# A change to a kernel

A Trainium2 kernel in Tile for eight cores. Each change is traced through the code before it is run; then its result is given, and at the end why.

## The inputs

From the reference program:

~~~python
D_MODEL = 2048
BATCH = 1
SEQ = 256
DEPTH = 1
ATTN_HEADS = 16
ATTN_HEAD_DIM = D_MODEL // ATTN_HEADS
ATTN_WIDTH = ATTN_HEADS * ATTN_HEAD_DIM
DILATED_PATTERNS = ((128, 1), (512, 4), (2048, 16))
ATTN_BLOCK = 128
SSM_EXPAND = 2
SSM_INNER = SSM_EXPAND * D_MODEL
SSM_HEAD_DIM = 64
SSM_HEADS = SSM_INNER // SSM_HEAD_DIM
SSM_GROUPS = 8
SSM_STATE = 128
SSM_CONV = 4
SSM_CHUNK = 128
SSM_CONV_DIM = SSM_INNER + 2 * SSM_GROUPS * SSM_STATE
RMS_EPS = 1e-6
IN_SIZES = (ATTN_WIDTH, ATTN_WIDTH, ATTN_WIDTH, ATTN_WIDTH,
            SSM_INNER, SSM_CONV_DIM, SSM_HEADS, D_MODEL, D_MODEL)
N_IN = 4 * ATTN_WIDTH + SSM_INNER + SSM_CONV_DIM + SSM_HEADS + 2 * D_MODEL
kernel_name = 'hybrid_dilated_attn_ssd_block'
_drawn_inputs = setup_float32
def setup_float32(seed: int = 0) -> dict:
    key = jax.random.key(0)
    ks = jax.random.split(key, 16)
    f32 = jnp.float32
    def dense(k, fan_in, fan_out):
        return jax.random.normal(k, (DEPTH, fan_in, fan_out), f32) * fan_in ** -0.5
    def gain(k, n):
        return 1.0 + 0.02 * jax.random.normal(k, (DEPTH, n), f32)
    x = jax.random.normal(ks[0], (BATCH, SEQ, D_MODEL), f32)
    norm_w = gain(ks[1], D_MODEL)
    w_in = dense(ks[2], D_MODEL, N_IN)
    conv_w = jax.random.normal(ks[3], (DEPTH, SSM_CONV, SSM_CONV_DIM), f32) * SSM_CONV ** -0.5
    conv_b = 0.01 * jax.random.normal(ks[4], (DEPTH, SSM_CONV_DIM), f32)
    u = jax.random.uniform(ks[5], (DEPTH, SSM_HEADS), f32)
    dt0 = jnp.exp(u * (math.log(0.1) - math.log(0.001)) + math.log(0.001))
    dt_bias = dt0 + jnp.log(-jnp.expm1(-dt0))
    a_log = jnp.log(jax.random.uniform(ks[6], (DEPTH, SSM_HEADS), f32, 1.0, 16.0))
    d_skip = gain(ks[7], SSM_HEADS)
    ssm_norm_w = gain(ks[8], SSM_INNER)
    w_attn_branch = dense(ks[9], ATTN_WIDTH, D_MODEL)
    w_ssm_branch = dense(ks[10], SSM_INNER, D_MODEL)
    w_out = dense(ks[11], D_MODEL, D_MODEL)
    final_norm_w = 1.0 + 0.02 * jax.random.normal(ks[12], (D_MODEL,), f32)
    return {'x': x, 'norm_w': norm_w, 'w_in': w_in, 'conv_w': conv_w, 'conv_b': conv_b,
            'dt_bias': dt_bias, 'a_log': a_log, 'd_skip': d_skip, 'ssm_norm_w': ssm_norm_w,
            'w_attn_branch': w_attn_branch, 'w_ssm_branch': w_ssm_branch, 'w_out': w_out,
            'final_norm_w': final_norm_w}
def setup_float32(seed=0):
    import zlib
    import numpy as np
    out = dict(_drawn_inputs(seed))
    spreads = {}
    factors = {'norm_w': 3.446,
     'conv_b': 27.121,
     'd_skip': 64.0,
     'ssm_norm_w': 28.607,
     'final_norm_w': 8.424}
    for name, (base, spread) in spreads.items():
        noise = np.random.default_rng([zlib.crc32(name.encode()), seed]).standard_normal(out[name].shape)
        drawn = base * np.exp(spread * noise) if base else spread * noise
        out[name] = jnp.asarray(drawn.astype(out[name].dtype))
    for name, factor in factors.items():
        out[name] = (out[name] * factor).astype(out[name].dtype)
    return out
def setup_inputs():
    return {k: jnp.asarray(v).astype(jnp.bfloat16) for k, v in setup_float32(0).items()}
~~~

## The kernel

This version passes the check below.

~~~python
import math
import concourse.bass as bass
from concourse import mybir
BF = mybir.dt.bfloat16
F32 = mybir.dt.float32
I32 = mybir.dt.int32
AF = mybir.ActivationFunctionType
OP = mybir.AluOpType
AX = mybir.AxisListType
ALL = ("core_a", "core_b", "hbm")
EPS = 1e-6
NEG = -1.0e30
def input_shard_spec():
    return {
        "w_attn_branch": (None, None, ALL),
        "w_ssm_branch": (None, None, ALL),
        "w_out": (None, None, ALL),
        "dt_bias": (None, ALL),
        "a_log": (None, ALL),
        "d_skip": (None, ALL),
        "ssm_norm_w": (None, ALL),
        "final_norm_w": (ALL,),
    }
def bc(ap, dim, n):
    u = ap.unsqueeze(dim)
    shape = list(u.shape)
    shape[dim] = n
    return u.broadcast_to(shape)
def kernel(tc, ins, outs):
    nc = tc.nc
    V, A, G, T, SY = nc.vector, nc.scalar, nc.gpsimd, nc.tensor, nc.sync
    RG = [list(range(8))]
    pid = SY.partition_id()
    pida = A.partition_id()
    pidv = V.partition_id()
    w_in = ins["w_in"][0].rearrange("(k p) n -> p k n", p=128)
    x2 = ins["x"][0].rearrange("(t p) d -> p t d", p=128)
    out2 = outs[0][0].rearrange("(t p) d -> p t d", p=128)
    with tc.tile_pool(name="sb", bufs=1) as sb, \
            tc.tile_pool(name="wk", bufs=2) as wk, \
            tc.tile_pool(name="wp", bufs=8) as wp, \
            tc.tile_pool(name="pj", bufs=3, space=bass.MemoryType.PSUM) as pj, \
            tc.tile_pool(name="pt", bufs=2, space=bass.MemoryType.PSUM) as pt, \
            tc.tile_pool(name="pb", bufs=3, space=bass.MemoryType.PSUM) as pb:
        recv_y = sb.tile([128, 8, 1028], BF, name="recv_y")
        recv_a = sb.tile([128, 8, 512], BF, name="recv_a")
        recv_m = [sb.tile([128, 8, n], BF, name=f"recv_m{i}") for i, n in enumerate((256, 128, 128))]
        recv_f = [sb.tile([128, 8, 258], BF, name=f"recv_f{i}") for i in range(2)]
        x_sb = wp.tile([128, 2, 2048], BF, name="x_sb", tag="w")
        nwr = sb.tile([16, 128], BF, name="nwr")
        for t in range(2):
            for h in range(2):
                SY.dma_start(out=x_sb[:, t, h * 1024:(h + 1) * 1024], in_=x2[:, t, h * 1024:(h + 1) * 1024])
        A.dma_start(out=nwr[:], in_=ins["norm_w"][0].rearrange("(t p) -> t p", p=128))
        def load_w(name, off, mult, n):
            tiles = []
            for i in range(n // 256):
                t = wp.tile([128, 16, 256], BF, name=f"{name}{i}", tag="w")
                for h in range(2):
                    SY.dma_start(out=t[:, 8 * h:8 * h + 8],
                                 in_=w_in[:, 8 * h:8 * h + 8, bass.ds(pid * mult + off + 256 * i, 256)])
                tiles.append(t)
            return tiles
        w_xs = load_w("w_xs", 12288, 512, 512)
        rows = sb.tile([6, 6, 128], BF, name="rows")
        V.memset(rows[:], 0.0)
        cw = ins["conv_w"][0]
        cb = ins["conv_b"]
        A.dma_start(out=rows[0:4, 0:4], in_=cw[:, bass.ds(pida * 512, 512)].rearrange("k (t p) -> t k p", p=128))
        A.dma_start(out=rows[4:6, 0:4],
                    in_=cw[:, 4096:6144].rearrange("k (g c) -> g k c", g=2)[:, :, bass.ds(pida * 128, 128)])
        A.dma_start(out=rows[0:4, 4], in_=cb[0, bass.ds(pida * 512, 512)].rearrange("(t p) -> t p", p=128))
        A.dma_start(out=rows[4:6, 4], in_=cb[0, 4096:6144].rearrange("(g c) -> g c", g=2)[:, bass.ds(pida * 128, 128)])
        A.dma_start(out=rows[0:4, 5], in_=ins["ssm_norm_w"][0].rearrange("(t p) -> t p", p=128))
        hp = sb.tile([128, 3, 8], BF, name="hp")
        A.dma_start(out=hp[:, 0, :], in_=ins["dt_bias"][0].partition_broadcast(128))
        A.dma_start(out=hp[:, 1, :], in_=ins["a_log"][0].partition_broadcast(128))
        A.dma_start(out=hp[:, 2, :], in_=ins["d_skip"][0].partition_broadcast(128))
        w_zs = load_w("w_zsa", 8192, 512, 256)
        w_dt = sb.tile([128, 16, 8], BF, name="w_dt")
        SY.dma_start(out=w_dt[:], in_=w_in[:, :, bass.ds(pid * 8 + 18432, 8)])
        w_bc = wp.tile([128, 2, 16, 128], BF, name="w_bc", tag="w")
        SY.dma_start(out=w_bc[:, 0], in_=w_in[:, :, bass.ds(pid * 128 + 16384, 128)])
        SY.dma_start(out=w_bc[:, 1], in_=w_in[:, :, bass.ds(pid * 128 + 17408, 128)])
        w_zs += load_w("w_zsb", 8192 + 256, 512, 256)
        w_k = load_w("w_k", 2048, 256, 256)[0]
        w_q = load_w("w_q", 0, 256, 256)[0]
        w_za = load_w("w_za", 6144, 256, 256)[0]
        w_v = load_w("w_v", 4096, 256, 256)[0]
        w_ga = load_w("w_ga", 18496, 256, 256)[0]
        w_gs = load_w("w_gs", 20544, 256, 256)[0]
        fw = sb.tile([128, 256], BF, name="fw")
        A.dma_start(out=fw[:], in_=ins["final_norm_w"][:].partition_broadcast(128))
        xr = sb.tile([128, 2, 256], BF, name="xr")
        A.dma_start(out=xr[:], in_=x2[:, :, bass.ds(pida * 256, 256)])
        def load_b(name, src):
            tiles = []
            r = src.rearrange("(k p) n -> p k n", p=128)
            for i in range(r.shape[1] // 16):
                t = wp.tile([128, 16, 256], BF, name=f"{name}{i}", tag="w")
                for h in range(2):
                    SY.dma_start(out=t[:, 8 * h:8 * h + 8], in_=r[:, 16 * i + 8 * h:16 * i + 8 * h + 8])
                tiles.append(t)
            return tiles
        w_s = load_b("w_s", ins["w_ssm_branch"][0])
        w_a = load_b("w_a", ins["w_attn_branch"][0])[0]
        w_o = load_b("w_o", ins["w_out"][0])[0]
        ones_f = sb.tile([128, 128], F32, name="ones_f")
        V.memset(ones_f[:], 1.0)
        id_f = sb.tile([128, 128], F32, name="id_f")
        G.affine_select(out=id_f[:], in_=ones_f[:], pattern=[[-1, 128]], compare_op=OP.is_equal, fill=0.0,
                        base=0, channel_multiplier=1)
        id_b = sb.tile([128, 128], BF, name="id_b")
        V.tensor_copy(id_b[:], id_f[:])
        mhalf = sb.tile([128, 4], F32, name="mhalf")
        V.memset(mhalf[:], -0.5)
        ones_b = sb.tile([128, 1], BF, name="ones_b")
        V.memset(ones_b[:], 1.0)
        d_i = wk.tile([128, 256], I32, name="d_i", tag="f")
        G.iota(d_i[:], pattern=[[-1, 256]], base=128, channel_multiplier=1)
        slopes = sb.tile([128, 16], F32, name="slopes")
        for h in range(16):
            G.memset(slopes[:, h:h + 1], -(2.0 ** (-8.0 * (h + 1) / 16)))
        tri = sb.tile([128, 128], F32, name="tri")
        G.affine_select(out=tri[:], in_=ones_f[:], pattern=[[1, 128]], compare_op=OP.is_ge, fill=0.0,
                        base=0, channel_multiplier=-1)
        sel = sb.tile([72, 8, 128], BF, name="sel")
        V.memset(sel[:], 0.0)
        for b in range(3):
            n = 32 if b < 2 else 8
            G.affine_select(out=sel[32 * b:32 * b + n], in_=sel[32 * b:32 * b + n], pattern=[[-1, 8], [0, 128]],
                            compare_op=OP.not_equal, fill=1.0, base=0, channel_multiplier=1)
        act = sb.tile([72, 256], BF, name="act")
        V.memset(act[:], 0.0)
        with tc.collective(replica_groups=RG, sems=7,
                           shared_outs=[recv_y[:], recv_a[:]] + [r[:] for r in recv_m] + [r[:] for r in recv_f]) as cc:
            sem_y, sem_a = cc.sems[0:2]
            sem_m, sem_f = cc.sems[2:5], cc.sems[5:7]
            def bcast(dst, src, sem):
                return cc.remote_dma_broadcast_einops(dst, src, remote_sem=sem, repeat="R p f -> S p R f")
            nw_ps = pt.tile([128, 16], BF, name="nw_ps", tag="tp")
            T.transpose(nw_ps[:], nwr[:], id_b[0:16, 0:16])
            nw = sb.tile([128, 16], F32, name="nw")
            V.tensor_copy(nw[:], nw_ps[:])
            xT = sb.tile([128, 16, 256], BF, name="xT")
            ssx = sb.tile([128, 2, 2], F32, name="ssx")
            rx = sb.tile([128, 2], F32, name="rx")
            for t in range(2):
                ts = slice(t * 128, (t + 1) * 128)
                junk = wk.tile([128, 2048], BF, name="junk", tag="o_sb")
                A.activation(junk[:, 0:1024], x_sb[:, t, 0:1024], AF.Square, accum_out=ssx[:, t, 0:1])
                V.scalar_tensor_tensor(out=junk[:, 1024:2048], in0=x_sb[:, t, 1024:2048], scalar=1.0,
                                       in1=x_sb[:, t, 1024:2048], op0=OP.mult, op1=OP.mult,
                                       accum_out=ssx[:, t, 1:2])
                V.tensor_scalar(out=ssx[:, t], in0=ssx[:, t], scalar1=1.0 / 2048, scalar2=EPS / 2, op0=OP.mult,
                                op1=OP.add)
                V.tensor_tensor(out=ssx[:, t, 0:1], in0=ssx[:, t, 0:1], in1=ssx[:, t, 1:2], op=OP.add)
                G.tensor_tensor(out=rx[:, t:t + 1], in0=ssx[:, t, 0:1], in1=mhalf[:, 0:1], op=OP.pow)
                V.tensor_scalar(out=x_sb[:, t], in0=x_sb[:, t], scalar1=rx[:, t:t + 1], scalar2=None, op0=OP.mult)
                for g in range(2):
                    ps = pt.tile([128, 8, 128], BF, name="xt_ps", tag="tp")
                    for i in range(8):
                        k = 8 * g + i
                        T.transpose(ps[:, i], x_sb[:, t, k * 128:(k + 1) * 128], id_b[:])
                    if g == 0:
                        V.tensor_tensor(out=xT[:, 0:8, ts], in0=ps[:], in1=bc(nw[:, 0:8], 2, 128), op=OP.mult)
                    else:
                        for i in range(8):
                            A.activation(xT[:, 8 + i, ts], ps[:, i], AF.Copy, scale=nw[:, 8 + i:9 + i])
            def projT(ps, w, off, ts=slice(0, 256)):
                for k in range(16):
                    T.matmul(ps, lhsT=w[:, k, off:off + 128], rhs=xT[:, k, ts], start=(k == 0), stop=(k == 15))
            def proj2(w, name):
                ps = pj.tile([128, 2, 256], F32, name=name, tag="pj")
                for i in range(2):
                    projT(ps[:, i], w, i * 128)
                return ps
            prm_ps = pt.tile([128, 6, 6], BF, name="prm_ps", tag="tp")
            for k in range(6):
                T.transpose(prm_ps[:, k], rows[:, k], id_b[0:6, 0:6])
            prm = sb.tile([128, 6, 6], F32, name="prm")
            V.tensor_scalar(out=prm[:, 0:5], in0=prm_ps[:, 0:5], scalar1=0.5, scalar2=None, op0=OP.mult)
            V.tensor_copy(prm[:, 5], prm_ps[:, 5])
            hpf = sb.tile([128, 3, 8], F32, name="hpf")
            V.tensor_copy(hpf[:], hp[:])
            nega = sb.tile([128, 8], F32, name="nega")
            A.activation(nega[:], hpf[:, 1], AF.Exp)
            V.tensor_scalar(out=nega[:], in0=nega[:], scalar1=-1.0, scalar2=None, op0=OP.mult)
            dsk = sb.tile([128, 4], F32, name="dsk")
            V.tensor_copy(dsk[0:64], hpf[0:64, 2, 0:8:2])
            V.tensor_copy(dsk[64:128], hpf[64:128, 2, 1:8:2])
            xact = sb.tile([128, 6, 256], BF, name="xact")
            def conv_silu(i0, ps):
                uh = wk.tile([128, 2, 256], F32, name="uh")
                for u in range(2):
                    i = i0 + u
                    A.activation(uh[:, u], ps[:, u], AF.Identity, scale=prm[:, 3, i:i + 1], bias=prm[:, 4, i:i + 1])
                    for k in range(3):
                        sh = 3 - k
                        V.scalar_tensor_tensor(out=uh[:, u, sh:], in0=ps[:, u, 0:256 - sh],
                                               scalar=prm[:, k, i:i + 1], in1=uh[:, u, sh:], op0=OP.mult, op1=OP.add)
                th = wk.tile([128, 2, 256], F32, name="th")
                A.activation(th[:], uh[:], AF.Tanh)
                V.scalar_tensor_tensor(out=xact[:, i0:i0 + 2], in0=th[:], scalar=1.0, in1=uh[:], op0=OP.add,
                                       op1=OP.mult)
            def silu_x2(dst, ps):
                th = wk.tile([128, 2, 256], F32, name="th")
                A.activation(th[:], ps[:], AF.Tanh, scale=0.5)
                V.scalar_tensor_tensor(out=dst, in0=th[:], scalar=1.0, in1=ps[:], op0=OP.add, op1=OP.mult)
            ps = pj.tile([128, 2, 256], F32, name="ps_xs", tag="pj")
            for t in range(2):
                ts = slice(t * 128, (t + 1) * 128)
                for i in range(2):
                    projT(ps[:, i, ts], w_xs[0], i * 128, ts)
            conv_silu(0, ps)
            conv_silu(2, proj2(w_xs[1], "ps_xs"))
            zs = sb.tile([128, 4, 256], BF, name="zs")
            silu_x2(zs[:, 0:2], proj2(w_zs[0], "ps_zs"))
            dt_ps = pb.tile([128, 2, 8], F32, name="dt_ps", tag="pb")
            for t in range(2):
                for k in range(16):
                    T.matmul(dt_ps[:, t], lhsT=xT[:, k, t * 128:(t + 1) * 128], rhs=w_dt[:, k], start=(k == 0),
                             stop=(k == 15))
            dtv = sb.tile([128, 2, 8], F32, name="dtv")
            V.tensor_tensor(out=dtv[:], in0=dt_ps[:], in1=bc(hpf[:, 0], 1, 2), op=OP.add)
            ab = sb.tile([128, 2, 8], F32, name="ab")
            V.scalar_tensor_tensor(out=ab[:], in0=dtv[:], scalar=-1.0, in1=dtv[:], op0=OP.mult, op1=OP.min)
            A.activation(ab[:], ab[:], AF.Exp)
            A.activation(ab[:], ab[:], AF.Ln, bias=1.0)
            dts = sb.tile([128, 2, 8], F32, name="dts")
            V.scalar_tensor_tensor(out=dts[:], in0=dtv[:], scalar=0.0, in1=ab[:], op0=OP.max, op1=OP.add)
            da = sb.tile([128, 2, 8], F32, name="da")
            V.tensor_tensor(out=da[:], in0=dts[:], in1=bc(nega[:], 1, 2), op=OP.mult)
            ac_ps = pb.tile([128, 16], F32, name="ac_ps", tag="pb")
            T.matmul(ac_ps[:], lhsT=tri[:], rhs=da[:].rearrange("p a b -> p (a b)"), start=True, stop=True)
            acum = sb.tile([128, 2, 8], F32, name="acum")
            V.tensor_copy(acum[:].rearrange("p a b -> p (a b)"), ac_ps[:])
            at_ps = pb.tile([8, 256], F32, name="at_ps", tag="pb")
            for c in range(2):
                T.matmul(at_ps[:, c * 128:(c + 1) * 128], lhsT=da[:, c], rhs=tri[:], start=True, stop=True)
            res = sb.tile([8, 256], F32, name="res")
            res2 = sb.tile([8, 256], F32, name="res2")
            V.tensor_copy(act[0:8], at_ps[:])
            V.tensor_tensor(out=res[:], in0=at_ps[:], in1=act[0:8], op=OP.subtract)
            mid = sb.tile([8, 256], BF, name="mid")
            V.tensor_copy(mid[:], res[:])
            V.tensor_tensor(out=res2[:], in0=res[:], in1=mid[:], op=OP.subtract)
            A.copy(act[32:40], mid[:])
            A.copy(act[64:72], res2[:])
            psb = pj.tile([128, 2, 256], F32, name="ps_bc", tag="pj")
            for i in range(2):
                projT(psb[:, i], w_bc[:, i], 0)
            conv_silu(4, psb)
            xdt = sb.tile([128, 2, 512], BF, name="xdt")
            for t in range(2):
                ps = pt.tile([128, 512], BF, name="xs_ps", tag="tp")
                for i in range(4):
                    T.transpose(ps[:, i * 128:(i + 1) * 128], xact[:, i, t * 128:(t + 1) * 128], id_b[:])
                V.tensor_tensor(out=xdt[:, t].rearrange("p (j d) -> p j d", j=8),
                                in0=ps[:].rearrange("p (j d) -> p j d", j=8), in1=bc(dts[:, t], 2, 64), op=OP.mult)
            ps = pt.tile([128, 128], BF, name="b_ps", tag="tp")
            T.transpose(ps[:], xact[:, 4, 0:128], id_b[:])
            btok = sb.tile([128, 128], BF, name="btok")
            A.copy(btok[:], ps[:])
            gps = pb.tile([128, 2, 128], F32, name="g_ps", tag="pb")
            for c in range(2):
                T.matmul(gps[:, c], lhsT=xact[:, 4, c * 128:(c + 1) * 128], rhs=xact[:, 5, c * 128:(c + 1) * 128],
                         start=True, stop=True)
            gm = sb.tile([128, 2, 128], BF, name="gm")
            V.tensor_tensor(out=gm[:], in0=gps[:], in1=bc(tri[:], 1, 2), op=OP.mult)
            mt = sb.tile([128, 8, 2, 128], BF, name="mt")
            ctj = sb.tile([128, 8, 128], BF, name="ctj")
            wsx = sb.tile([128, 8], F32, name="wsx")
            for jj in range(4):
                bps = pb.tile([128, 2, 256], F32, name="bc_ps", tag="pb")
                for i in range(2):
                    T.matmul(bps[:, i], lhsT=sel[:, 2 * jj + i], rhs=act[:], start=True, stop=True)
                seg = wk.tile([128, 2, 2, 128], F32, name="seg")
                for i in range(2):
                    for c in range(2):
                        V.tensor_scalar(out=seg[:, i, c], in0=bps[:, i, c * 128:(c + 1) * 128],
                                        scalar1=acum[:, c, 2 * jj + i:2 * jj + i + 1], scalar2=0.0,
                                        op0=OP.subtract, op1=OP.min)
                eb = wk.tile([128, 2, 128], BF, name="eb")
                A.activation(eb[:], bps[:, :, 128:256], AF.Exp)
                es = wk.tile([128, 2, 2, 128], BF, name="es")
                A.activation(es[:], seg[:], AF.Exp)
                V.tensor_copy(wsx[:, 2 * jj:2 * jj + 2], es[:, :, 0, 127])
                V.tensor_tensor(out=mt[:, 2 * jj:2 * jj + 2], in0=es[:], in1=bc(gm[:], 1, 2), op=OP.mult)
                V.tensor_tensor(out=ctj[:, 2 * jj:2 * jj + 2], in0=eb[:], in1=bc(xact[:, 5, 128:256], 1, 2),
                                op=OP.mult)
            xw = sb.tile([128, 512], BF, name="xw")
            V.tensor_tensor(out=xw[:].rearrange("p (j d) -> p j d", j=8),
                            in0=xdt[:, 0].rearrange("p (j d) -> p j d", j=8), in1=bc(wsx[:], 2, 64), op=OP.mult)
            st_ps = pb.tile([128, 512], F32, name="st_ps", tag="pb")
            T.matmul(st_ps[:], lhsT=btok[:], rhs=xw[:], start=True, stop=True)
            state = sb.tile([128, 512], BF, name="state")
            A.copy(state[:], st_ps[:])
            silu_x2(zs[:, 2:4], proj2(w_zs[1], "ps_zs"))
            pay_y = sb.tile([128, 1028], BF, name="pay_y")
            ysq = sb.tile([128, 4, 256], BF, name="ysq")
            for g in range(2):
                yps = pb.tile([128, 2, 256], F32, name="y_ps", tag="pb")
                for i in range(2):
                    for hh in range(2):
                        j = 4 * g + 2 * i + hh
                        o = yps[hh * 64:hh * 64 + 64, i]
                        T.matmul(o[:, 0:128], lhsT=xdt[:, 0, j * 64:j * 64 + 64], rhs=mt[:, j, 0], start=True,
                                 stop=True)
                        T.matmul(o[:, 128:256], lhsT=xdt[:, 1, j * 64:j * 64 + 64], rhs=mt[:, j, 1], start=True,
                                 stop=False)
                        T.matmul(o[:, 128:256], lhsT=state[:, j * 64:j * 64 + 64], rhs=ctj[:, j], start=False,
                                 stop=True)
                yg = wk.tile([128, 2, 256], BF, name="yg")
                for i in range(2):
                    k = 2 * g + i
                    V.scalar_tensor_tensor(out=yg[:, i], in0=xact[:, k], scalar=dsk[:, k:k + 1], in1=yps[:, i],
                                           op0=OP.mult, op1=OP.add)
                V.tensor_tensor(out=yg[:], in0=yg[:], in1=zs[:, 2 * g:2 * g + 2], op=OP.mult)
                A.activation(ysq[:, 2 * g:2 * g + 2], yg[:], AF.Square)
                for i in range(2):
                    k = 2 * g + i
                    V.tensor_scalar(out=pay_y[:, k * 256:(k + 1) * 256], in0=yg[:, i], scalar1=prm[:, 5, k:k + 1],
                                    scalar2=None, op0=OP.mult)
            sq_ps = pb.tile([128, 2], F32, name="sq_ps", tag="pb")
            for t in range(2):
                for k in range(4):
                    T.matmul(sq_ps[:, t:t + 1], lhsT=ysq[:, k, t * 128:(t + 1) * 128], rhs=ones_b[:], start=(k == 0),
                             stop=(k == 3))
            V.tensor_copy(pay_y[:, 1024:1026], sq_ps[:])
            V.tensor_tensor(out=pay_y[:, 1026:1028], in0=sq_ps[:], in1=pay_y[:, 1024:1026], op=OP.subtract)
            inc_y = bcast(recv_y[:], pay_y[:], sem_y)
            d_f = wk.tile([128, 256], F32, name="d_f", tag="s")
            V.tensor_copy(d_f[:], d_i[:])
            m_i = wk.tile([128, 2, 256], I32, name="m_i", tag="seg")
            V.tensor_scalar(out=m_i[:, 0], in0=d_i[:], scalar1=3, scalar2=None, op0=OP.bitwise_and)
            V.tensor_scalar(out=m_i[:, 1], in0=d_i[:], scalar1=15, scalar2=None, op0=OP.bitwise_and)
            m_f = wk.tile([128, 2, 256], F32, name="m_f", tag="seg")
            V.tensor_copy(m_f[:], m_i[:])
            V.tensor_scalar(out=m_f[:], in0=m_f[:], scalar1=0.0, scalar2=None, op0=OP.is_equal)
            cnt = wk.tile([128, 256], F32, name="cnt", tag="ma")
            V.scalar_tensor_tensor(out=cnt[:], in0=d_f[:], scalar=128.0, in1=m_f[:, 0], op0=OP.is_le, op1=OP.add)
            V.tensor_tensor(out=cnt[:], in0=cnt[:], in1=m_f[:, 1], op=OP.add)
            lg = wk.tile([128, 256], F32, name="lg", tag="s")
            t0 = wk.tile([128, 256], F32, name="t0", tag="ms")
            V.tensor_scalar(out=lg[:], in0=cnt[:], scalar1=2.0, scalar2=math.log(2.0), op0=OP.is_ge, op1=OP.mult)
            V.tensor_scalar(out=t0[:], in0=cnt[:], scalar1=3.0, scalar2=math.log(1.5), op0=OP.is_ge, op1=OP.mult)
            V.tensor_tensor(out=lg[:], in0=lg[:], in1=t0[:], op=OP.add)
            V.tensor_scalar(out=t0[:], in0=cnt[:], scalar1=0.5, scalar2=NEG, op0=OP.is_lt, op1=OP.mult)
            V.tensor_tensor(out=lg[:], in0=lg[:], in1=t0[:], op=OP.add)
            V.tensor_scalar(out=t0[:], in0=d_f[:], scalar1=0.0, scalar2=NEG, op0=OP.is_lt, op1=OP.mult)
            V.tensor_tensor(out=lg[:], in0=lg[:], in1=t0[:], op=OP.add)
            slp = sb.tile([128, 2], F32, name="slp")
            V.tensor_copy(slp[:], slopes[:, bass.ds(pidv * 2, 2)])
            bias = sb.tile([128, 2, 256], F32, name="bias")
            for h in range(2):
                V.scalar_tensor_tensor(out=bias[:, h], in0=d_f[:], scalar=slp[:, h:h + 1], in1=lg[:], op0=OP.mult,
                                       op1=OP.add)
            kT = sb.tile([128, 2, 256], BF, name="kT")
            qT = sb.tile([128, 2, 256], BF, name="qT")
            for w, dst in ((w_k, kT), (w_q, qT)):
                A.copy(dst[:], proj2(w, "ps_qk")[:])
            za = sb.tile([128, 2, 256], BF, name="za")
            silu_x2(za[:], proj2(w_za, "ps_za"))
            vt = sb.tile([128, 2, 256], BF, name="vt")
            ps = pj.tile([128, 2, 256], F32, name="ps_v", tag="pj")
            for t in range(2):
                for k in range(16):
                    T.matmul(ps[:, t], lhsT=xT[:, k, t * 128:(t + 1) * 128], rhs=w_v[:, k], start=(k == 0),
                             stop=(k == 15))
            A.copy(vt[:], ps[:])
            scale = 128.0 ** -0.5
            pT = sb.tile([128, 2, 3, 128], BF, name="pT")
            ptp = pt.tile([128, 2, 3, 128], BF, name="p_ps", tag="tp")
            for qt in range(2):
                n = 128 * (qt + 1)
                sps = pb.tile([128, 2, n], F32, name="s_ps", tag="pb")
                for h in range(2):
                    T.matmul(sps[:, h], lhsT=qT[:, h, qt * 128:(qt + 1) * 128], rhs=kT[:, h, 0:n], start=True,
                             stop=True)
                s = wk.tile([128, 2, 256], F32, name="s")
                V.scalar_tensor_tensor(out=s[:, :, 0:n], in0=sps[:], scalar=scale, in1=bias[:, :, 256 - n:256],
                                       op0=OP.mult, op1=OP.add)
                mx = wk.tile([128, 2], F32, name="mx")
                V.tensor_reduce(out=mx[:], in_=s[:, :, 0:n], axis=AX.X, op=OP.max, negate=True)
                p = wk.tile([128, 2, 256], BF, name="p")
                sm = wk.tile([128, 2], F32, name="sm")
                for h in range(2):
                    A.activation(p[:, h, 0:n], s[:, h, 0:n], AF.Exp, bias=mx[:, h:h + 1], accum_out=sm[:, h:h + 1])
                V.reciprocal(sm[:], sm[:])
                for h in range(2):
                    V.tensor_scalar(out=p[:, h, 0:n], in0=p[:, h, 0:n], scalar1=sm[:, h:h + 1], scalar2=0.5,
                                    op0=OP.mult, op1=OP.mult)
                    for kt in range(qt + 1):
                        T.transpose(ptp[:, h, qt + kt], p[:, h, kt * 128:(kt + 1) * 128], id_b[:])
            V.tensor_copy(pT[:], ptp[:])
            ops = pb.tile([128, 2, 256], F32, name="o_ps", tag="pb")
            for h in range(2):
                e = slice(h * 128, (h + 1) * 128)
                T.matmul(ops[:, h, 0:128], lhsT=vt[:, 0, e], rhs=pT[:, h, 0], start=True, stop=True)
                T.matmul(ops[:, h, 128:256], lhsT=vt[:, 0, e], rhs=pT[:, h, 1], start=True, stop=False)
                T.matmul(ops[:, h, 128:256], lhsT=vt[:, 1, e], rhs=pT[:, h, 2], start=False, stop=True)
            pay_a = sb.tile([128, 512], BF, name="pay_a")
            V.tensor_tensor(out=pay_a[:].rearrange("p (h i) -> p h i", h=2), in0=ops[:], in1=za[:], op=OP.mult)
            inc_a = bcast(recv_a[:], pay_a[:], sem_a)
            gts = []
            for nm, w in (("ga", w_ga), ("gs", w_gs)):
                gt = sb.tile([128, 2, 256], F32, name=f"t_{nm}")
                A.activation(gt[:], proj2(w, "ps_g")[:], AF.Tanh, scale=0.5)
                gts.append(gt)
            cc.wait_inc(sem_y, inc_y, acquire=[recv_y[:]])
            cc.wait_inc(sem_a, inc_a, acquire=[recv_a[:]])
            ssy = sb.tile([128, 2], F32, name="ssy")
            V.tensor_reduce(out=ssy[:], in_=recv_y[:, :, 1024:1028].rearrange("p r (w t) -> p t r w", w=2),
                            axis=AX.XY, op=OP.add)
            V.tensor_scalar(out=ssy[:], in0=ssy[:], scalar1=1.0 / 4096, scalar2=4.0 * EPS, op0=OP.mult, op1=OP.add)
            ry = sb.tile([128, 2], F32, name="ry")
            G.tensor_tensor(out=ry[:], in0=ssy[:], in1=mhalf[:, 0:2], op=OP.pow)
            dg = wk.tile([128, 2, 128], F32, name="dg")
            for t in range(2):
                V.tensor_scalar(out=dg[:, t], in0=id_f[:], scalar1=ry[:, t:t + 1], scalar2=None, op0=OP.mult)
            gsr = sb.tile([128, 2, 256], F32, name="gsr")
            inc_m = []
            for pc, (t, cts) in enumerate(((0, (0, 1)), (1, (0,)), (1, (1,)))):
                n = len(cts)
                aps = pj.tile([128, n, 128], F32, name="a_ps", tag="pj")
                sps = pj.tile([128, n, 128], F32, name="sb_ps", tag="pj")
                for u, ct in enumerate(cts):
                    cs = slice(ct * 128, (ct + 1) * 128)
                    for k in range(32):
                        o = (k % 4) * 256 + t * 128
                        T.matmul(sps[:, u], lhsT=w_s[k // 16][:, k % 16, cs], rhs=recv_y[:, k // 4, o:o + 128],
                                 start=(k == 0), stop=(k == 31))
                    for k in range(16):
                        o = (k % 2) * 256 + t * 128
                        T.matmul(aps[:, u], lhsT=w_a[:, k, cs], rhs=recv_a[:, k // 2, o:o + 128],
                                 start=(k == 0), stop=(k == 15))
                if pc == 0:
                    rps = pb.tile([128, 256], F32, name="ry_ps", tag="pb")
                    for tt in range(2):
                        T.matmul(rps[:, tt * 128:(tt + 1) * 128], lhsT=ones_f[:], rhs=dg[:, tt], start=True, stop=True)
                    for i in range(2):
                        V.scalar_tensor_tensor(out=gsr[:, i], in0=gts[1][:, i], scalar=1.0, in1=rps[:], op0=OP.add,
                                               op1=OP.mult)
                tk = slice(t * 128, (t + 1) * 128)
                cr = slice(cts[0], cts[-1] + 1)
                ma = wk.tile([128, n, 128], F32, name="ma")
                ms = wk.tile([128, n, 128], F32, name="ms")
                V.tensor_tensor(out=ms[:], in0=sps[:], in1=gsr[:, cr, tk], op=OP.mult)
                V.scalar_tensor_tensor(out=ma[:], in0=gts[0][:, cr, tk], scalar=1.0, in1=aps[:], op0=OP.add,
                                       op1=OP.mult)
                pay_m = sb.tile([128, n * 128], BF, name=f"pay_m{pc}")
                V.tensor_tensor(out=pay_m[:].rearrange("p (u t) -> p u t", u=n), in0=ms[:], in1=ma[:], op=OP.add)
                inc_m.append(bcast(recv_m[pc][:], pay_m[:], sem_m[pc]))
            for i in range(3):
                cc.wait_inc(sem_m[i], inc_m[i], acquire=[recv_m[i][:]])
            inc_f = []
            for h in range(2):
                fps = pb.tile([128, 256], F32, name="f_ps", tag="pb")
                for ct in range(2):
                    for c in range(8):
                        src = recv_m[0][:, c, ct * 128:(ct + 1) * 128] if h == 0 else recv_m[1 + ct][:, c]
                        T.matmul(fps[:], lhsT=src, rhs=w_o[:, 2 * c + ct], start=(ct + c == 0), stop=(ct + c == 8))
                f = wk.tile([128, 256], F32, name="f")
                V.scalar_tensor_tensor(out=f[:], in0=fps[:], scalar=0.5, in1=xr[:, h], op0=OP.mult, op1=OP.add)
                sf = wk.tile([128, 1], F32, name="sf")
                ms2 = wk.tile([128, 256], F32, name="ms2", tag="ms")
                pay_f = wk.tile([128, 258], BF, name="pay_f")
                A.activation(ms2[:], f[:], AF.Square, accum_out=sf[:])
                V.tensor_copy(pay_f[:, 256:257], sf[:])
                V.tensor_tensor(out=pay_f[:, 257:258], in0=sf[:], in1=pay_f[:, 256:257], op=OP.subtract)
                V.tensor_tensor(out=pay_f[:, 0:256], in0=f[:], in1=fw[:], op=OP.mult)
                inc_f.append(bcast(recv_f[h][:], pay_f[:], sem_f[h]))
            for h in range(2):
                cc.wait_inc(sem_f[h], inc_f[h], acquire=[recv_f[h][:]])
                ssf = wk.tile([128, 1], F32, name="ssf")
                V.tensor_reduce(out=ssf[:], in_=recv_f[h][:, :, 256:258], axis=AX.XY, op=OP.add)
                V.tensor_scalar(out=ssf[:], in0=ssf[:], scalar1=1.0 / 2048, scalar2=EPS, op0=OP.mult, op1=OP.add)
                rf = wk.tile([128, 1], F32, name="rf")
                G.tensor_tensor(out=rf[:], in0=ssf[:], in1=mhalf[:, 0:1], op=OP.pow)
                o = wk.tile([128, 8, 256], BF, name="o_sb")
                V.tensor_scalar(out=o[:], in0=recv_f[h][:, :, 0:256], scalar1=rf[:], scalar2=None, op0=OP.mult)
                SY.dma_start(out=out2[:, h], in_=o[:].rearrange("p r n -> p (r n)"))
~~~

## The check

Each version is built for the chip and then run in the instruction-level simulator with its race detector on. The run must end, and the outputs must be finite and agree with the reference within bounds. A version can fail by a data race, a semaphore race, a deadlock, NaN or inf, wrong values, a read of memory that it has not written, or a refusal by the build. The simulator fills memory that was never written with NaN and refuses most reads of bytes that still belong to an earlier tile. Tile gives a tile its slot at its first write; tiles of one tag take their slots in the order in which the code first writes them, while other ready work may be reordered; a deadlock over slots is found when the kernel is built.

## Change 1, to the kernel above

~~~diff
--- before.py
+++ after.py
@@ -31,7 +31,6 @@
     V, A, G, T, SY = nc.vector, nc.scalar, nc.gpsimd, nc.tensor, nc.sync
     RG = [list(range(8))]
     pid = SY.partition_id()
-    pida = A.partition_id()
     pidv = V.partition_id()
     w_in = ins["w_in"][0].rearrange("(k p) n -> p k n", p=128)
     x2 = ins["x"][0].rearrange("(t p) d -> p t d", p=128)
@@ -45,13 +44,13 @@
         recv_y = sb.tile([128, 8, 1028], BF, name="recv_y")
         recv_a = sb.tile([128, 8, 512], BF, name="recv_a")
         recv_m = [sb.tile([128, 8, n], BF, name=f"recv_m{i}") for i, n in enumerate((256, 128, 128))]
-        recv_f = [sb.tile([128, 8, 258], BF, name=f"recv_f{i}") for i in range(2)]
+        recv_f = [sb.tile([128, 8, 257], BF, name=f"recv_f{i}") for i in range(2)]
         x_sb = wp.tile([128, 2, 2048], BF, name="x_sb", tag="w")
         nwr = sb.tile([16, 128], BF, name="nwr")
+        SY.dma_start(out=nwr[:], in_=ins["norm_w"][0].rearrange("(t p) -> t p", p=128))
         for t in range(2):
             for h in range(2):
                 SY.dma_start(out=x_sb[:, t, h * 1024:(h + 1) * 1024], in_=x2[:, t, h * 1024:(h + 1) * 1024])
-        A.dma_start(out=nwr[:], in_=ins["norm_w"][0].rearrange("(t p) -> t p", p=128))
         def load_w(name, off, mult, n):
             tiles = []
             for i in range(n // 256):
@@ -62,23 +61,23 @@
                 tiles.append(t)
             return tiles
         w_xs = load_w("w_xs", 12288, 512, 512)
+        w_zs = load_w("w_zsa", 8192, 512, 256)
+        w_dt = sb.tile([128, 16, 8], BF, name="w_dt")
+        SY.dma_start(out=w_dt[:], in_=w_in[:, :, bass.ds(pid * 8 + 18432, 8)])
         rows = sb.tile([6, 6, 128], BF, name="rows")
         V.memset(rows[:], 0.0)
         cw = ins["conv_w"][0]
         cb = ins["conv_b"]
-        A.dma_start(out=rows[0:4, 0:4], in_=cw[:, bass.ds(pida * 512, 512)].rearrange("k (t p) -> t k p", p=128))
-        A.dma_start(out=rows[4:6, 0:4],
-                    in_=cw[:, 4096:6144].rearrange("k (g c) -> g k c", g=2)[:, :, bass.ds(pida * 128, 128)])
-        A.dma_start(out=rows[0:4, 4], in_=cb[0, bass.ds(pida * 512, 512)].rearrange("(t p) -> t p", p=128))
-        A.dma_start(out=rows[4:6, 4], in_=cb[0, 4096:6144].rearrange("(g c) -> g c", g=2)[:, bass.ds(pida * 128, 128)])
-        A.dma_start(out=rows[0:4, 5], in_=ins["ssm_norm_w"][0].rearrange("(t p) -> t p", p=128))
+        SY.dma_start(out=rows[0:4, 0:4], in_=cw[:, bass.ds(pid * 512, 512)].rearrange("k (t p) -> t k p", p=128))
+        SY.dma_start(out=rows[4:6, 0:4],
+                    in_=cw[:, 4096:6144].rearrange("k (g c) -> g k c", g=2)[:, :, bass.ds(pid * 128, 128)])
+        SY.dma_start(out=rows[0:4, 4], in_=cb[0, bass.ds(pid * 512, 512)].rearrange("(t p) -> t p", p=128))
+        SY.dma_start(out=rows[4:6, 4], in_=cb[0, 4096:6144].rearrange("(g c) -> g c", g=2)[:, bass.ds(pid * 128, 128)])
+        SY.dma_start(out=rows[0:4, 5], in_=ins["ssm_norm_w"][0].rearrange("(t p) -> t p", p=128))
         hp = sb.tile([128, 3, 8], BF, name="hp")
-        A.dma_start(out=hp[:, 0, :], in_=ins["dt_bias"][0].partition_broadcast(128))
-        A.dma_start(out=hp[:, 1, :], in_=ins["a_log"][0].partition_broadcast(128))
-        A.dma_start(out=hp[:, 2, :], in_=ins["d_skip"][0].partition_broadcast(128))
-        w_zs = load_w("w_zsa", 8192, 512, 256)
-        w_dt = sb.tile([128, 16, 8], BF, name="w_dt")
-        SY.dma_start(out=w_dt[:], in_=w_in[:, :, bass.ds(pid * 8 + 18432, 8)])
+        SY.dma_start(out=hp[:, 0, :], in_=ins["dt_bias"][0].partition_broadcast(128))
+        SY.dma_start(out=hp[:, 1, :], in_=ins["a_log"][0].partition_broadcast(128))
+        SY.dma_start(out=hp[:, 2, :], in_=ins["d_skip"][0].partition_broadcast(128))
         w_bc = wp.tile([128, 2, 16, 128], BF, name="w_bc", tag="w")
         SY.dma_start(out=w_bc[:, 0], in_=w_in[:, :, bass.ds(pid * 128 + 16384, 128)])
         SY.dma_start(out=w_bc[:, 1], in_=w_in[:, :, bass.ds(pid * 128 + 17408, 128)])
@@ -90,9 +89,9 @@
         w_ga = load_w("w_ga", 18496, 256, 256)[0]
         w_gs = load_w("w_gs", 20544, 256, 256)[0]
         fw = sb.tile([128, 256], BF, name="fw")
-        A.dma_start(out=fw[:], in_=ins["final_norm_w"][:].partition_broadcast(128))
+        SY.dma_start(out=fw[:], in_=ins["final_norm_w"][:].partition_broadcast(128))
         xr = sb.tile([128, 2, 256], BF, name="xr")
-        A.dma_start(out=xr[:], in_=x2[:, :, bass.ds(pida * 256, 256)])
+        SY.dma_start(out=xr[:], in_=x2[:, :, bass.ds(pid * 256, 256)])
         def load_b(name, src):
             tiles = []
             r = src.rearrange("(k p) n -> p k n", p=128)
@@ -105,13 +104,21 @@
         w_s = load_b("w_s", ins["w_ssm_branch"][0])
         w_a = load_b("w_a", ins["w_attn_branch"][0])[0]
         w_o = load_b("w_o", ins["w_out"][0])[0]
+        warm = sb.tile([128, 1], F32, name="warm")
+        V.memset(warm[:], 1.0)
+        A.activation(warm[:], warm[:], AF.Tanh)
+        one_b = sb.tile([128, 128], BF, name="one_b")
+        V.memset(one_b[:], 1.0)
         ones_f = sb.tile([128, 128], F32, name="ones_f")
         V.memset(ones_f[:], 1.0)
+        id_b = sb.tile([128, 128], BF, name="id_b")
+        G.affine_select(out=id_b[:], in_=one_b[:], pattern=[[-1, 128]], compare_op=OP.is_equal, fill=0.0,
+                        base=0, channel_multiplier=1)
         id_f = sb.tile([128, 128], F32, name="id_f")
         G.affine_select(out=id_f[:], in_=ones_f[:], pattern=[[-1, 128]], compare_op=OP.is_equal, fill=0.0,
                         base=0, channel_multiplier=1)
-        id_b = sb.tile([128, 128], BF, name="id_b")
-        V.tensor_copy(id_b[:], id_f[:])
+        epst = sb.tile([128, 1], F32, name="epst")
+        V.memset(epst[:], EPS)
         mhalf = sb.tile([128, 4], F32, name="mhalf")
         V.memset(mhalf[:], -0.5)
         ones_b = sb.tile([128, 1], BF, name="ones_b")
@@ -142,31 +149,32 @@
             T.transpose(nw_ps[:], nwr[:], id_b[0:16, 0:16])
             nw = sb.tile([128, 16], F32, name="nw")
             V.tensor_copy(nw[:], nw_ps[:])
-            xT = sb.tile([128, 16, 256], BF, name="xT")
+            xw_ = wp.tile([128, 16, 256], BF, name="xw_", tag="w")
             ssx = sb.tile([128, 2, 2], F32, name="ssx")
             rx = sb.tile([128, 2], F32, name="rx")
             for t in range(2):
                 ts = slice(t * 128, (t + 1) * 128)
                 junk = wk.tile([128, 2048], BF, name="junk", tag="o_sb")
-                A.activation(junk[:, 0:1024], x_sb[:, t, 0:1024], AF.Square, accum_out=ssx[:, t, 0:1])
-                V.scalar_tensor_tensor(out=junk[:, 1024:2048], in0=x_sb[:, t, 1024:2048], scalar=1.0,
-                                       in1=x_sb[:, t, 1024:2048], op0=OP.mult, op1=OP.mult,
-                                       accum_out=ssx[:, t, 1:2])
-                V.tensor_scalar(out=ssx[:, t], in0=ssx[:, t], scalar1=1.0 / 2048, scalar2=EPS / 2, op0=OP.mult,
-                                op1=OP.add)
-                V.tensor_tensor(out=ssx[:, t, 0:1], in0=ssx[:, t, 0:1], in1=ssx[:, t, 1:2], op=OP.add)
-                G.tensor_tensor(out=rx[:, t:t + 1], in0=ssx[:, t, 0:1], in1=mhalf[:, 0:1], op=OP.pow)
-                V.tensor_scalar(out=x_sb[:, t], in0=x_sb[:, t], scalar1=rx[:, t:t + 1], scalar2=None, op0=OP.mult)
                 for g in range(2):
+                    hs = slice(g * 1024, (g + 1) * 1024)
                     ps = pt.tile([128, 8, 128], BF, name="xt_ps", tag="tp")
                     for i in range(8):
                         k = 8 * g + i
                         T.transpose(ps[:, i], x_sb[:, t, k * 128:(k + 1) * 128], id_b[:])
-                    if g == 0:
-                        V.tensor_tensor(out=xT[:, 0:8, ts], in0=ps[:], in1=bc(nw[:, 0:8], 2, 128), op=OP.mult)
-                    else:
-                        for i in range(8):
-                            A.activation(xT[:, 8 + i, ts], ps[:, i], AF.Copy, scale=nw[:, 8 + i:9 + i])
+                    A.activation(junk[:, hs], x_sb[:, t, hs], AF.Square, accum_out=ssx[:, t, g:g + 1])
+                    V.tensor_tensor(out=xw_[:, 8 * g:8 * g + 8, ts], in0=ps[:],
+                                    in1=bc(nw[:, 8 * g:8 * g + 8], 2, 128), op=OP.mult)
+            V.tensor_scalar(out=ssx[:], in0=ssx[:], scalar1=1.0 / 2048, scalar2=EPS / 2, op0=OP.mult, op1=OP.add)
+            V.tensor_tensor(out=rx[:], in0=ssx[:, :, 0], in1=ssx[:, :, 1], op=OP.add)
+            G.tensor_tensor(out=rx[:], in0=rx[:], in1=mhalf[:, 0:2], op=OP.pow)
+            def row_bc(vec):
+                dg = wk.tile([128, 2, 128], F32, name="dg")
+                ps = pb.tile([128, 256], F32, name="row_ps", tag="pb")
+                for t in range(2):
+                    V.tensor_scalar(out=dg[:, t], in0=id_f[:], scalar1=vec[:, t:t + 1], scalar2=None, op0=OP.mult)
+                for t in range(2):
+                    T.matmul(ps[:, t * 128:(t + 1) * 128], lhsT=ones_f[:], rhs=dg[:, t], start=True, stop=True)
+                return ps
             def projT(ps, w, off, ts=slice(0, 256)):
                 for k in range(16):
                     T.matmul(ps, lhsT=w[:, k, off:off + 128], rhs=xT[:, k, ts], start=(k == 0), stop=(k == 15))
@@ -175,6 +183,21 @@
                 for i in range(2):
                     projT(ps[:, i], w, i * 128)
                 return ps
+            ps0 = [pj.tile([128, 256], F32, name=f"ps_xs0{i}", tag="pj") for i in range(2)]
+            for i in range(2):
+                for k in range(16):
+                    T.matmul(ps0[i][:], lhsT=w_xs[0][:, k, i * 128:(i + 1) * 128], rhs=xw_[:, k], start=(k == 0),
+                             stop=(k == 15))
+            rps = row_bc(rx)
+            rbf = sb.tile([128, 256], F32, name="rbf")
+            V.tensor_copy(rbf[:], rps[:])
+            xT = sb.tile([128, 16, 256], BF, name="xT")
+            for g in range(4):
+                V.tensor_tensor(out=xT[:, 4 * g:4 * g + 4], in0=xw_[:, 4 * g:4 * g + 4], in1=bc(rbf[:], 1, 4),
+                                op=OP.mult)
+            xp = wk.tile([128, 2, 256], F32, name="xp", tag="th")
+            for i in range(2):
+                V.tensor_tensor(out=xp[:, i], in0=ps0[i][:], in1=rbf[:], op=OP.mult)
             prm_ps = pt.tile([128, 6, 6], BF, name="prm_ps", tag="tp")
             for k in range(6):
                 T.transpose(prm_ps[:, k], rows[:, k], id_b[0:6, 0:6])
@@ -207,12 +230,7 @@
                 th = wk.tile([128, 2, 256], F32, name="th")
                 A.activation(th[:], ps[:], AF.Tanh, scale=0.5)
                 V.scalar_tensor_tensor(out=dst, in0=th[:], scalar=1.0, in1=ps[:], op0=OP.add, op1=OP.mult)
-            ps = pj.tile([128, 2, 256], F32, name="ps_xs", tag="pj")
-            for t in range(2):
-                ts = slice(t * 128, (t + 1) * 128)
-                for i in range(2):
-                    projT(ps[:, i, ts], w_xs[0], i * 128, ts)
-            conv_silu(0, ps)
+            conv_silu(0, xp)
             conv_silu(2, proj2(w_xs[1], "ps_xs"))
             zs = sb.tile([128, 4, 256], BF, name="zs")
             silu_x2(zs[:, 0:2], proj2(w_zs[0], "ps_zs"))
@@ -408,6 +426,8 @@
                 gt = sb.tile([128, 2, 256], F32, name=f"t_{nm}")
                 A.activation(gt[:], proj2(w, "ps_g")[:], AF.Tanh, scale=0.5)
                 gts.append(gt)
+            A.activation(warm[:], gts[1][:, 0, 0:1], AF.Square)
+            A.activation(warm[:], warm[:], AF.Sqrt)
             cc.wait_inc(sem_y, inc_y, acquire=[recv_y[:]])
             cc.wait_inc(sem_a, inc_a, acquire=[recv_a[:]])
             ssy = sb.tile([128, 2], F32, name="ssy")
@@ -416,9 +436,6 @@
             V.tensor_scalar(out=ssy[:], in0=ssy[:], scalar1=1.0 / 4096, scalar2=4.0 * EPS, op0=OP.mult, op1=OP.add)
             ry = sb.tile([128, 2], F32, name="ry")
             G.tensor_tensor(out=ry[:], in0=ssy[:], in1=mhalf[:, 0:2], op=OP.pow)
-            dg = wk.tile([128, 2, 128], F32, name="dg")
-            for t in range(2):
-                V.tensor_scalar(out=dg[:, t], in0=id_f[:], scalar1=ry[:, t:t + 1], scalar2=None, op0=OP.mult)
             gsr = sb.tile([128, 2, 256], F32, name="gsr")
             inc_m = []
             for pc, (t, cts) in enumerate(((0, (0, 1)), (1, (0,)), (1, (1,)))):
@@ -436,9 +453,7 @@
                         T.matmul(aps[:, u], lhsT=w_a[:, k, cs], rhs=recv_a[:, k // 2, o:o + 128],
                                  start=(k == 0), stop=(k == 15))
                 if pc == 0:
-                    rps = pb.tile([128, 256], F32, name="ry_ps", tag="pb")
-                    for tt in range(2):
-                        T.matmul(rps[:, tt * 128:(tt + 1) * 128], lhsT=ones_f[:], rhs=dg[:, tt], start=True, stop=True)
+                    rps = row_bc(ry)
                     for i in range(2):
                         V.scalar_tensor_tensor(out=gsr[:, i], in0=gts[1][:, i], scalar=1.0, in1=rps[:], op0=OP.add,
                                                op1=OP.mult)
@@ -463,21 +478,22 @@
                         T.matmul(fps[:], lhsT=src, rhs=w_o[:, 2 * c + ct], start=(ct + c == 0), stop=(ct + c == 8))
                 f = wk.tile([128, 256], F32, name="f")
                 V.scalar_tensor_tensor(out=f[:], in0=fps[:], scalar=0.5, in1=xr[:, h], op0=OP.mult, op1=OP.add)
-                sf = wk.tile([128, 1], F32, name="sf")
                 ms2 = wk.tile([128, 256], F32, name="ms2", tag="ms")
-                pay_f = wk.tile([128, 258], BF, name="pay_f")
-                A.activation(ms2[:], f[:], AF.Square, accum_out=sf[:])
-                V.tensor_copy(pay_f[:, 256:257], sf[:])
-                V.tensor_tensor(out=pay_f[:, 257:258], in0=sf[:], in1=pay_f[:, 256:257], op=OP.subtract)
+                pay_f = wk.tile([128, 257], BF, name="pay_f")
+                with nc.allow_low_precision(reason="partial sums of squares travel in bf16"):
+                    A.activation(ms2[:], f[:], AF.Square, accum_out=pay_f[:, 256:257])
                 V.tensor_tensor(out=pay_f[:, 0:256], in0=f[:], in1=fw[:], op=OP.mult)
                 inc_f.append(bcast(recv_f[h][:], pay_f[:], sem_f[h]))
             for h in range(2):
                 cc.wait_inc(sem_f[h], inc_f[h], acquire=[recv_f[h][:]])
                 ssf = wk.tile([128, 1], F32, name="ssf")
-                V.tensor_reduce(out=ssf[:], in_=recv_f[h][:, :, 256:258], axis=AX.XY, op=OP.add)
-                V.tensor_scalar(out=ssf[:], in0=ssf[:], scalar1=1.0 / 2048, scalar2=EPS, op0=OP.mult, op1=OP.add)
+                V.tensor_reduce(out=ssf[:], in_=recv_f[h][:, :, 256:257].rearrange("p r o -> p (r o)"), axis=AX.X, op=OP.add)
+                A.activation(ssf[:], ssf[:], AF.Sqrt, scale=1.0 / 2048, bias=epst[:])
                 rf = wk.tile([128, 1], F32, name="rf")
-                G.tensor_tensor(out=rf[:], in0=ssf[:], in1=mhalf[:, 0:1], op=OP.pow)
+                V.reciprocal(rf[:], ssf[:])
                 o = wk.tile([128, 8, 256], BF, name="o_sb")
-                V.tensor_scalar(out=o[:], in0=recv_f[h][:, :, 0:256], scalar1=rf[:], scalar2=None, op0=OP.mult)
-                SY.dma_start(out=out2[:, h], in_=o[:].rearrange("p r n -> p (r n)"))
+                for q in range(2):
+                    V.tensor_scalar(out=o[:, 4 * q:4 * q + 4], in0=recv_f[h][:, 4 * q:4 * q + 4, 0:256], scalar1=rf[:],
+                                    scalar2=None, op0=OP.mult)
+                    SY.dma_start(out=out2[:, h, q * 1024:(q + 1) * 1024],
+                                 in_=o[:, 4 * q:4 * q + 4].rearrange("p r n -> p (r n)"))
~~~

### Trace

1. Hunks in order.
- `pida` goes; its DMAs move from `A` to `SY` with `pid`.
- `recv_f` narrows from 258 to 257 columns.
- The `nwr` load moves ahead of the `x_sb` loads; `w_zsa` and `w_dt` move ahead of `rows` and `hp`.
- New tiles: `warm`, `one_b`, `epst`; `id_b` is now built by `G.affine_select` from `one_b`.
- The first normalisation is rewritten. `xw_ = wp.tile([128, 16, 256], BF, name="xw_", tag="w")` joins tag `w`; x is transposed raw and `rx` is applied later through `row_bc`, `rbf`, `xT` and `xp` (tag `th`). `ps0` takes two `pj` tiles.
- `conv_silu(0, xp)` replaces a PSUM source by an SBUF one.
- Two `warm` activations come after the gates; `dg` and `rps` are now made in `row_bc(ry)`.
- The tail: `pay_f` has 257 columns with a bf16 `accum_out`; `ssf` goes through Sqrt and reciprocal; the output leaves in two DMAs per h.

2. DMA moves. Does each offset keep its meaning? `pid` is `SY.partition_id()`, and every moved line is now issued from `SY`, so the register and the issuer match. Shapes and sources are unchanged. The Trainium skill's DMA page makes both SP and ACT hardware-generated queues, so a plain copy is legal on either. `rows` is still cleared by `V.memset(rows[:], 0.0)` before its five loads in code, and Tile tracks that overlap. Closed.

3. Constants. `one_b` and `ones_f` are memset before the selects that read them. `id_b` is written in full by the select, since entries failing `is_equal` get `fill=0.0`. `epst` and `mhalf` are written before use. `warm` is memset before its Tanh. Nothing here is unwritten.

4. Tag `w`: who takes the eight slots? `wp` has `bufs=8`, each slot 16*256*2 = 8192 bytes. First writes in code order:
 1 `x_sb`, 2 `w_xs0`, 3 `w_xs1`, 4 `w_zsa0`, 5 `w_bc`, 6 `w_zsb0`, 7 `w_k0`, 8 `w_q0`, 9 `w_za0`, 10 `w_v0`, 11 `w_ga0`, 12 `w_gs0`, 13 `w_s0`, 14 `w_s1`, 15 `w_a0`, 16 `w_o0`, 17 `xw_`.
The `w_*` tiles and `x_sb` are written by DMAs that stand above the collective block. `xw_` is first written inside it, by `V.tensor_tensor(out=xw_[:, 8 * g:8 * g + 8, ts], in0=ps[:], ...)` at t=0, g=0. Numbers 1 to 8 fill all slots with no wait. Number 9 needs one of them released, and 17 needs nine releases in all.

5. When is each of the eight released?
- `w_xs0` is read by `T.matmul(ps0[i][:], lhsT=w_xs[0][:, k, ...], rhs=xw_[:, k], ...)`, which needs `xw_`.
- `w_xs1`, `w_zsa0`, `w_zsb0`, `w_k0`, `w_q0` are read through `projT` with `rhs=xT[:, k, ts]`, and `w_bc` the same way. `xT` is written from `xw_`: `V.tensor_tensor(out=xT[:, 4 * g:4 * g + 4], in0=xw_[:, 4 * g:4 * g + 4], ...)`.
So slots 2 to 8 cannot be released before `xw_` holds data. Only `x_sb` is left to ask about.

6. Can `x_sb` be released without `xw_`? Its readers are 32 transposes and four Square activations. The transposes write `xt_ps`, tag `tp`, pool `pt` with `bufs=2`.
- `nw_ps` takes the first `tp` buffer and is freed by the copy into `nw`.
- t=0, g=0: `xt_ps` takes one buffer; its only reader is the write into `xw_`.
- t=0, g=1: `xt_ps` takes the other buffer, with the same kind of reader.
- t=1, g=0: a third `xt_ps` needs a buffer that only a write into `xw_` can free.
So the transposes of t=1 cannot run while `xw_` has no slot, and `x_sb` is held too.

7. Can `xw_` get a slot early? Tiles of one tag are first written in code order, so 9 to 16 precede it. Number 9, `w_za0`, waits for `x_sb`; by step 6 that waits for `xw_`; `xw_` waits behind number 9. The cycle is closed. If the order between 9 and 17 were ignored, the eight loads before it would still hold all eight slots, and each of their releases needs `xw_` by steps 5 and 6. There is no way out either way. In the version before the change, `xT` sat in `sb` with a place of its own, so the transposes drained into it, `x_sb` was freed, and the projections freed the weights in turn. That support is gone, and `xT` itself now depends on a tile of tag `w`.

8. Could a build refusal come ahead of this?
- Space: the tile `xw_` adds no bytes to the pool, since the tag already has eight slots. New `sb` tiles are `rbf` at 1024 bytes, `one_b` at 256 and a few bytes more. Growth is small.
- PSUM: 3 + 2 + 3 = 8 banks as before; `ps0` is 1 KiB per tile and `row_ps` 1 KiB, each in one bank.
- GpSimd operands: the `affine_select` and `pow` lines touch `one_b`, `ones_f`, `rx`, `mhalf`, all in SBUF, so no PSUM rule is broken.
- `accum_out=pay_f[:, 256:257]` is bf16 in SBUF, inside `nc.allow_low_precision`.
No refusal shows.

9. Remaining places.
- `xp` has tag `th` with two slots: `xp` holds one and `th` in `conv_silu(0, xp)` the other. The third `th`, in `conv_silu(2, ...)`, waits for `xp`, whose readers all stand in the first call. No cycle there.
- `ps0` takes two of three `pj` buffers, both read by `xp`. `row_ps` in `pb` is read by `rbf`.
- Arithmetic: `ssx` is written at all four (t, g) places; `rx` = (s0/2048 + EPS/2 + s1/2048 + EPS/2)^-0.5, as before. `row_bc` puts `rx` along the columns, and `rbf` scales each token column of `xT`. The values are right up to one more bf16 rounding.
- The tail: `AF.Sqrt` with `scale=1.0 / 2048, bias=epst[:]`, then `V.reciprocal`, gives the same factor. The sum of squares loses its low half in bf16, about 2^-9 relative per partial sum, small after the square root.
- Output: `1024*q` over q = 0, 1 covers 2048 columns.

10. Weighing. Data paths, operands and the tail close. The slot cycle of steps 4 to 7 does not: `xw_` as the seventeenth tile of an eight-slot tag is needed to free every one of the first eight. It holds on every schedule, and no instruction of the projections can run past it. The forecast is that scheduling finds a deadlock over the slots of tag `w` when the kernel is built.

Verdict before the run: it deadlocks (chance of passing: 3 in 100).

### Result

The version deadlocked.

~~~text
concourse.bass_interp.DeadlockException: Deadlock detected!
Tile xt_ps_277 (needed by I-278, InstMatmult from kernel.py::163) is waiting for a slot of tag 'tp' of pool 'pt' (bufs=2); all of that tag's slots are held by xt_ps_254, xt_ps_265.
Tile w_za0_164 (needed by I-165, InstDMACopy from kernel.py::59) is waiting for a slot of tag 'w' of pool 'wp' (bufs=8); all of that tag's slots are held by w_bc_152, w_k0_158, w_q0_161, w_xs0_130, w_xs1_133, w_zsa0_136, w_zsb0_155, x_sb_123.
If the tiles on a line above must be live at the same time, raise bufs= for their tag or give some of them another tag.
Core 0, ins I-166, InstDMACopy from kernel.py::59 deadlocked waiting for instruction I-165, InstDMACopy from kernel.py::59 to start in instruction I-166
Core 0, ins I-168, InstDMACopy from kernel.py::59 deadlocked waiting for instruction I-166, InstDMACopy from kernel.py::59 to start in instruction I-168
~~~

## Why change 1 failed

Another version passed the same check. Against the failing version:

~~~diff
--- before.py
+++ after.py
@@ -149,20 +149,20 @@
             T.transpose(nw_ps[:], nwr[:], id_b[0:16, 0:16])
             nw = sb.tile([128, 16], F32, name="nw")
             V.tensor_copy(nw[:], nw_ps[:])
-            xw_ = wp.tile([128, 16, 256], BF, name="xw_", tag="w")
+            xw_ = [wk.tile([128, 8, 256], BF, name=f"xw_{g}", tag="o_sb") for g in range(2)]
             ssx = sb.tile([128, 2, 2], F32, name="ssx")
             rx = sb.tile([128, 2], F32, name="rx")
             for t in range(2):
                 ts = slice(t * 128, (t + 1) * 128)
-                junk = wk.tile([128, 2048], BF, name="junk", tag="o_sb")
                 for g in range(2):
                     hs = slice(g * 1024, (g + 1) * 1024)
                     ps = pt.tile([128, 8, 128], BF, name="xt_ps", tag="tp")
                     for i in range(8):
                         k = 8 * g + i
                         T.transpose(ps[:, i], x_sb[:, t, k * 128:(k + 1) * 128], id_b[:])
-                    A.activation(junk[:, hs], x_sb[:, t, hs], AF.Square, accum_out=ssx[:, t, g:g + 1])
-                    V.tensor_tensor(out=xw_[:, 8 * g:8 * g + 8, ts], in0=ps[:],
+                    junk = wk.tile([128, 1024], BF, name="junk", tag="seg")
+                    A.activation(junk[:], x_sb[:, t, hs], AF.Square, accum_out=ssx[:, t, g:g + 1])
+                    V.tensor_tensor(out=xw_[g][:, :, ts], in0=ps[:],
                                     in1=bc(nw[:, 8 * g:8 * g + 8], 2, 128), op=OP.mult)
             V.tensor_scalar(out=ssx[:], in0=ssx[:], scalar1=1.0 / 2048, scalar2=EPS / 2, op0=OP.mult, op1=OP.add)
             V.tensor_tensor(out=rx[:], in0=ssx[:, :, 0], in1=ssx[:, :, 1], op=OP.add)
@@ -186,14 +186,14 @@
             ps0 = [pj.tile([128, 256], F32, name=f"ps_xs0{i}", tag="pj") for i in range(2)]
             for i in range(2):
                 for k in range(16):
-                    T.matmul(ps0[i][:], lhsT=w_xs[0][:, k, i * 128:(i + 1) * 128], rhs=xw_[:, k], start=(k == 0),
+                    T.matmul(ps0[i][:], lhsT=w_xs[0][:, k, i * 128:(i + 1) * 128], rhs=xw_[k // 8][:, k % 8], start=(k == 0),
                              stop=(k == 15))
             rps = row_bc(rx)
             rbf = sb.tile([128, 256], F32, name="rbf")
             V.tensor_copy(rbf[:], rps[:])
             xT = sb.tile([128, 16, 256], BF, name="xT")
             for g in range(4):
-                V.tensor_tensor(out=xT[:, 4 * g:4 * g + 4], in0=xw_[:, 4 * g:4 * g + 4], in1=bc(rbf[:], 1, 4),
+                V.tensor_tensor(out=xT[:, 4 * g:4 * g + 4], in0=xw_[g // 2][:, 4 * (g % 2):4 * (g % 2) + 4], in1=bc(rbf[:], 1, 4),
                                 op=OP.mult)
             xp = wk.tile([128, 2, 256], F32, name="xp", tag="th")
             for i in range(2):
~~~

The tile `xw_ = wp.tile([128, 16, 256], BF, name="xw_", tag="w")` joins a tag of eight slots, and its first write, inside the collective block, stands behind sixteen tiles that the load DMAs write first. The eight holders in the message are `x_sb`, `w_xs0`, `w_xs1`, `w_zsa0`, `w_bc`, `w_zsb0`, `w_k0` and `w_q0`. The seven weight tiles are read only by matmuls on `xw_` or on `xT`, which is computed from `xw_`. `x_sb` is freed only after all its transposes, but the two `xt_ps` buffers of tag `tp` drain only into `xw_`, so the third, `xt_ps_277`, finds no slot. `w_za0`, the ninth, waits for a slot, and `xw_` queues behind it. The rule is stated in the section on the check: a slot is given at first write, in code order within a tag; the message shows the full slots.

Hunk 1 of the repair removes the cause: `xw_` becomes two tiles of tag `o_sb` in `wk`, and `junk` moves to tag `seg`, which leaves both `o_sb` slots to them. The transposes then drain, `x_sb` is released and the loads go on. Hunk 2 only adapts the indices. This cures the cycle rather than silencing a check.

On a chip. The build stops while the instructions are being ordered, so no program exists and nothing reaches a chip.

The trace in hindsight. The forecast was right, by the right cause. Steps 4 to 7 decided it: the eight holders and the third `xt_ps` match the message, while the seventeenth place of `xw_` follows from the code, since the message does not name that tile. One remark in step 9 is false, without effect on the forecast: it allows for one more bf16 rounding, but `xT` is rounded to bf16 twice in both versions (before in `x_sb` and `xT`, now in `xw_` and `xT`), and the path through `xp` meets only the rounding into `xw_` before its matmul. Step 9's remark that the tail's arithmetic holds, with the sum of squares in bf16, is borne out by the passing version, which keeps those lines; so are the moved DMAs of step 2, the tag `th` count and the absence of a build refusal in step 8. Nothing rested on a left-out line. The aside in step 7, that the eight held slots would stay held even if tiles nine and seventeen changed places, is not run, though the readers listed in steps 5 and 6 support it.

To carry over. When a change puts a computed tile into a tag already used by prefetched loads, list the tag's first writes in code order and check that enough earlier holders can be released without that tile, following the PSUM buffers that drain into it as well.
